# A change to a kernel

A Trainium2 kernel in raw Bass. Each change is traced through the code before it is run; then its result is given, and at the end why.

## The inputs

From the reference program:

~~~python
D_MODEL = 1024
BATCH = 1
SEQ = 512
DEPTH = 2
CHUNK = 64
Q_BLOCK = 128
PLE_DIM = 256
MIX_WIDTH = D_MODEL // 2
POOL_WINDOWS = (2, 4, 8, 16)
POOL_GROUPS = len(POOL_WINDOWS)
POOL_GROUP_DIM = MIX_WIDTH // POOL_GROUPS
CONV_WIDTH = 3
ATTN_HEADS = 4
ATTN_HEAD_DIM = MIX_WIDTH // (2 * ATTN_HEADS)
ATTN_V_DIM = 2 * ATTN_HEAD_DIM
ATTN_QK_WIDTH = ATTN_HEADS * 2 * ATTN_HEAD_DIM
ATTN_V_WIDTH = ATTN_HEADS * ATTN_V_DIM
N_BRANCHES = 3
D_IN = 4 * MIX_WIDTH + 2 * ATTN_QK_WIDTH + ATTN_V_WIDTH + N_BRANCHES * D_MODEL
D_FF = 4 * D_MODEL
EPS = 1e-6
NEG_INF = -1e30
GRID_W = 64
CTX_LEN = 256
N_EVEN = (DEPTH + 1) // 2
N_ODD = DEPTH // 2
N_MOD = 6
D_FF_2 = 4 * D_MODEL
HEAD_DIM = D_MODEL // 16
MLA_HEADS = 8
MLA_NOPE = HEAD_DIM
MLA_ROPE = HEAD_DIM // 2
MLA_V = HEAD_DIM
MLA_Q_LORA = 3 * D_MODEL // 8
MLA_KV_LORA = D_MODEL // 4
GQA_HEADS = 8
GQA_KV_HEADS = 2
GQA_DIM = HEAD_DIM
ATTN_IN = sum(ATTN_PARTS)
MIX_WIDTH_2 = MLA_HEADS * MLA_V + GQA_HEADS * GQA_DIM
def setup_inputs(seed=0):
    out = dict(first_inputs(seed))
    for name, value in second_inputs(seed + 1).items():
        if name != "x":
            out[name + "_2"] = value
    return out
def setup_inputs(seed=0):
    import zlib
    import numpy as np
    out = dict(_drawn_inputs(seed))
    spreads = {}
    factors = {'lam_q1': 4.707,
     'lam_q2': 3.337,
     'norm_ple_g': 3.513,
     'ctx_2': 7.004,
     'norm2_g_2': 8.0,
     'a_q_a_g_2': 8.0,
     'a_w_q_b_2': 5.865,
     'a_kv_a_g_2': 8.0,
     'a_q_norm_g_2': 33.458,
     'a_k_norm_g_2': 32.538,
     'h_f_freq_2': 25.332,
     'final_g_2': 2.736,
     'h_w_in_2': 3.159,
     'h_conv_w_2': 3.365,
     'h_conv_b_2': 8.0,
     'h_f_w1_2': 3.28,
     'h_f_w2_2': 3.31,
     'h_f_b2_2': 3.405,
     'h_f_w3_2': 3.234,
     'h_f_b3_2': 7.055,
     'h_f_w4_2': 3.024,
     'h_skip_2': 8.0,
     'h_w_out_2': 3.19}
    for name, (base, spread) in spreads.items():
        noise = np.random.default_rng([zlib.crc32(name.encode()), seed]).standard_normal(out[name].shape)
        drawn = base * np.exp(spread * noise) if base else spread * noise
        out[name] = jnp.asarray(drawn.astype(out[name].dtype))
    for name, factor in factors.items():
        out[name] = (out[name] * factor).astype(out[name].dtype)
    return out
~~~

## The kernel

This version passes the check below. Parts that the changes do not touch are left out, as marked.

~~~python
import math
from collections import deque
from contextlib import ExitStack
import numpy as np
import concourse.bass as bass
from concourse import mybir
F32 = mybir.dt.float32
FR = mybir.dt.float32r
ALU = mybir.AluOpType
ACT = mybir.ActivationFunctionType
AXX = mybir.AxisListType.X
S = 512
D = 1024
NC = 256
# ... lines 15 to 35 left out
    at, n = {}, 0
    for name, l, _, k in param_layout():
        at[(name, l)] = n
# ... lines 39 to 44 left out
    bd = np.zeros((128, 128))
# ... lines 46 to 66 left out
    row, col = (t // 64).astype(np.float32), (t % 64).astype(np.float32)
# ... lines 68 to 85 left out
    hi, lo = math.log(1e-2) / 0.3, math.log(1e-2) / 1.5
# ... lines 87 to 92 left out
class Engines:
# ... lines 94 to 96 left out
    def put(self, e, fn, after=(), mark=True, sem=None, by=1):
        sem = sem or e
        if mark:
            self.n[sem] = self.n.get(sem, 0) + by
        self.q[e].append((tuple(after), fn, sem if mark else None, by))
        return (sem, self.n.get(sem, 0))
    def run(self, e, eng, sems):
        seen = {}
        for after, fn, sem, by in self.q[e]:
# ... lines 106 to 109 left out
            for s, v in need.items():
                eng.wait_ge(sems[s], v)
# ... lines 112 to 115 left out
class Slots:
    def __init__(self, items):
        self.free = deque((i, ()) for i in items)
    def take(self):
        return self.free.popleft()
    def done(self, item, *marks):
        self.free.append((item, marks))
class Program:
    def __init__(self, plan, sizes_only):
        self.E = Engines()
# ... lines 126 to 129 left out
    def act(self, out, in_, func, after=(), **kw):
        return self.E.put("act", lambda e: e.activation(out, in_, func, **kw), after)
    def tt(self, out, a, b, op, after=(), eng="dve"):
        return self.E.put(eng, lambda e: e.tensor_tensor(out, a, b, op), after)
    def ts(self, out, a, s1, s2, op0, op1=None, after=(), eng="dve"):
        if op1 is None:
            return self.E.put(eng, lambda e: e.tensor_scalar(out, a, s1, None, op0), after)
        return self.E.put(eng, lambda e: e.tensor_scalar(out, a, s1, s2, op0, op1), after)
    def stt(self, out, a, s, b, op0, op1, after=()):
        return self.E.put("dve", lambda e: e.scalar_tensor_tensor(out=out, in0=a, scalar=s, in1=b, op0=op0, op1=op1),
                          after)
    def copy(self, out, in_, after=(), eng="dve"):
        return self.E.put(eng, lambda e: e.tensor_copy(out, in_), after)
    def memset(self, out, v, after=(), eng="dve"):
        return self.E.put(eng, lambda e: e.memset(out, v), after)
    def recip(self, out, in_, after=()):
        return self.E.put("dve", lambda e: e.reciprocal(out, in_), after)
    def dma(self, out, in_, sem, after=(), eng="sp"):
        return self.E.put(eng, lambda e: e.dma_start(out, in_() if callable(in_) else in_), after, sem=sem, by=16)
    def mm(self, out, items, after=(), start=True, stop=True):
        n = len(items)
        for i, (w, x, marks) in enumerate(items):
            a = tuple(marks) + (tuple(after) if i == 0 else ())
            def go(e, w=w, x=x, i=i):
                return e.matmul(out, w, x, start=(start and i == 0), stop=(stop and i == n - 1),
                                skip_group_check=True)
            r = self.E.put("pe", go, a, mark=(i == n - 1))
        return r
    def mm3(self, out, items, after=(), start=True, stop=True):
        flat = []
        for (wh, wl), (xh, xl), marks in items:
            flat += [(wh, xh, marks), (wh, xl, ()), (wl, xh, ())]
        return self.mm(out, flat, after, start, stop)
    def transpose(self, out, in_, after=()):
        return self.E.put("pe", lambda e: e.transpose(out, in_, self.ident), after)
    def split(self, dst, src, after=(), eng="act", sub="dve"):
# ... lines 166 to 171 left out
    def later(self, fn):
        self.pending.append(fn)
    def flush(self):
        fns, self.pending = self.pending, []
        for fn in fns:
            fn()
    def flush_all(self):
        while self.pending:
            self.flush()
    def chunk(self, pieces, split=True):
        i = len(self.record)
        p = max(x[2] for x in pieces)
        n = sum(x[-1] for x in pieces)
        assert n <= CH
        self.record.append((pieces, p, n, split))
        if self.dry:
            self.cur = i
            return self.staged(i, p, n, split)
        self.ahead()
        return self.stage.pop(i)
    def ahead(self):
        while self.next < min(len(self.record) + 1, len(self.plan)):
            _, p, n, split = self.plan[self.next]
# ... lines 195 to 198 left out
    def staged(self, i, p, n, split):
        r, free = self.raws.take()
# ... lines 201 to 216 left out
        def free(*marks):
            ring.done(slot, *marks)
            if not self.dry:
                self.ahead()
        c.free = free
        return c
    @staticmethod
    def piece(name, l, r0, kt, c0, nc, p=128):
        return (name, l, p, r0, kt, c0, nc, kt * nc)
class Chunk:
    pass
def allocate(nc, ctx):
    _, NP = param_columns()
    def sb(name, shape, dt=F32):
        return ctx.enter_context(nc.sbuf_tensor(name, shape, dt))
    return dict(
        Hs=sb("Hs", [128, 8, S]), UH=sb("UH", [128, 8, S], FR), UL=sb("UL", [128, 8, S], FR),
        raw=sb("raw", [128, NRAW * CH]), wh=sb("wh", [128, NSPLIT * CH], FR), wl=sb("wl", [128, NSPLIT * CH], FR),
        RH=sb("RH", [128, 8, S], FR), RL=sb("RL", [128, 8, S], FR), FA=sb("FA", [128, 14336]),
        SC=sb("SC", [128, 4, 528]), PB=sb("PB", [128, 2304]), PR=sb("PR", [128, NP]),
        CO=sb("CO", [128, sum(CWIDTH)]), ST=sb("ST", [128, 8, 8]), MOD=sb("MOD", [128, 2, 48, 2]),
        MC=sb("MC", [128, 24]), XS=sb("XS", [128, 32]),
        PS=ctx.enter_context(nc.psum_tensor("PS", [128, 8 * 512], F32)))
def build(nc, aps, bufs, ctx, plan, offset):
# ... lines 241 to 244 left out
    at, _ = param_columns()
    Hs, UH, UL, raw, wh, wl, RH, RL, FA, SC, PB, PR, CO, ST, MOD, MC, XS, PS = (bufs[n] for n in (
# ... lines 247 to 249 left out
    banks, scs, sts = Slots(range(8)), Slots(range(4)), Slots(range(8))
    g.wall = aps.get("wall")
    co, o = {}, 0
    for n, w in zip(CONSTS, CWIDTH):
        co[n] = CO[:, o:o + w]
        o += w
    g.ident = co["ident"]
    def col(name, l, j=0, p=128):
        c = at[(name, l)] + j
        return PR[0:p, c:c + 1]
    def bank(b, n=512, p=128):
        return PS[0:p, b * 512:b * 512 + n]
    def fa(o, n, p=128):
        return FA[0:p, o:o + n]
    def fat(o, k, n=512):
        return FA[:, o + k * n:o + (k + 1) * n]
    def sc(i, a=16, b=528, p=128):
        return SC[0:p, i, a:b]
    def U(k):
# ... lines 269 to 271 left out
    def piece(*a, **k):
        return g.piece(*a, **k)
    act, tt, ts, stt, mm, mm3 = g.act, g.tt, g.ts, g.stt, g.mm, g.mm3
    MUL, ADD, SUB, MAX = ALU.mult, ALU.add, ALU.subtract, ALU.max
    pr = (g.dma(PR[:, :], aps["params"], "ld_par", eng="act"), g.dma(CO[:, :], aps["consts"], "ld_con", eng="act"))
    hl = g.dma(Hs[:, :, :], aps["xT"].rearrange("(k p) s -> p k s", p=128), "ld_x", eng="act")
    hm = [(hl,) + pr] * 8
    def rstd(tiles, lhs, count, width=512, p=128):
        b, bf = banks.take()
        for k, (x, marks) in enumerate(tiles):
            q, qf = scs.take()
            a = act(sc(q, 16, 16 + width, p), x, ACT.Square, tuple(marks) + qf)
            m = mm(bank(b, width), [(lhs, sc(q, 16, 16 + width, p), (a,) + pr)], bf if k == 0 else (),
                   start=(k == 0), stop=(k == len(tiles) - 1))
            scs.done(q, m)
        r, rf = scs.take()
        v = sc(r, 16, 16 + width)
        t = ts(v, bank(b, width), 1.0 / count, EPS, MUL, ADD, (m,) + rf)
        banks.done(b, t)
        t = act(v, v, ACT.Sqrt, (t,))
        t = g.recip(v, v, (t,))
        return r, v, t
# ... lines 294 to 317 left out
    def norm_to(dst, src, marks, gcols, shift=None, free=(), width=512, ready=None):
# ... lines 319 to 336 left out
    def norm_h(gcols, shift=None, extra=()):
        return norm_to(U, lambda k: Hs[:, k, :], [m + tuple(extra) for m in hcur[0]], gcols, shift, ufree[0],
                       ready=ssq["rstd"])
    def head_norm(tiles, x, gcol, count, marks, k, width=512, then=None):
        (src, sm), = tiles
# ... lines 342 to 358 left out
    modm = {}
# ... lines 360 to 367 left out
        b, bf = banks.take()
# ... lines 369 to 381 left out
    def chunk8(name, l, c0, x, xm, use, r0=0, together=False):
        c = g.chunk([piece(name, l, r0, 8, c0, 256)])
        if together:
            bs = [banks.take() for _ in range(2)]
            for k in range(8):
                es = [mm3(bank(bs[m][0]), [(c.pair(256 * k + 128 * m), x(k), xm[k])], bs[m][1] + c.ready if k == 0 else (),
                          start=(k == 0), stop=(k == 7)) for m in range(2)]
            c.free(es[1])
            g.flush()
            for m in range(2):
                banks.done(bs[m][0], *use(m, bank(bs[m][0]), es[m]))
            return es[1]
        for m in range(2):
            b, bf = banks.take()
            e = mm3(bank(b), [(c.pair(256 * k + 128 * m), x(k), xm[k]) for k in range(8)], bf + c.ready)
            if m == 1:
                c.free(e)
            g.flush()
            banks.done(b, *use(m, bank(b), e))
# ... lines 401 to 404 left out
    def add_h(m, src, e, scale=None, last=True):
        if scale is None:
            t = tt(Hs[:, m, :], src, Hs[:, m, :], ADD, (e,) + tuple(hcur[0][m]))
        else:
            t = stt(Hs[:, m, :], src, scale, Hs[:, m, :], MUL, ADD, (e,) + tuple(hcur[0][m]))
        hcur[0] = [(t,) if k == m else x for k, x in enumerate(hcur[0])]
        if last:
            square_h(m, (t,))
        return t
    rfree = [()]
    ufree = [()]
    def mlp(um, up, down, l, scale=None):
        hid = [()] * 8
        for q in range(4):
            hm2 = [None] * 8
            for j in range(4):
                def use(m, src, e, j=j):
                    k = 2 * j + m
                    s, sf = scs.take()
                    a = act(sc(s), src, ACT.Relu, (e,) + sf)
                    t = tt(sc(s), src, sc(s), MUL, (a,))
                    d = g.split(R(k), sc(s), (t,) + tuple(hid[k]) + tuple(rfree[0]))
                    scs.done(s, d)
                    hm2[k] = (d,)
                    return (t,)
                last = chunk8(up, l, 1024 * q + 256 * j, U, um, use, together=(q == 0 and j == 0))
            rfree[0] = ()
            for j in range(4):
                def use(m, src, e, j=j):
                    k = 2 * j + m
                    return (add_h(k, src, e, None if scale is None else scale(k), last=(q == 3)),)
                e = chunk8(down, l, 256 * j, R, hm2, use, r0=1024 * q)
            hid = [(e,)] * 8
# ... lines 438 to 443 stand in the diff
        lam_init = 0.8 - 0.6 * math.exp(-0.3 * l)
        um = norm_h(lambda k: col("norm_mix_g", l, k))
        u_all = tuple(x for m in um for x in m)
        fence = famark[0]
        z = tt(XS[:, 16:18], PR[:, at[("lam_q1", l)]:at[("lam_q1", l)] + 2],
               PR[:, at[("lam_k1", l)]:at[("lam_k1", l)] + 2], MUL, pr + (sil,))
        b, bf = banks.take()
        e = mm(bank(b, 2), [(co["ones"], XS[:, 16:18], (z,))], bf)
        z = act(XS[:, 18:20], bank(b, 2), ACT.Exp, (e,))
        banks.done(b, z)
        z = tt(XS[:, 20:21], XS[:, 19:20], XS[:, 18:19], SUB, (z,))
        nlam = ts(XS[:, 20:21], XS[:, 20:21], -lam_init, None, ADD, None, (z,))
        subg = ts(XS[:, 21:22], col("sub_norm_g", l), 1.0 - lam_init, None, MUL, None, pr)
        qm, km = [None] * 4, [None] * 4
        for name, c0, base, marks in (("q_norm_g", 2048, LQ, qm), ("k_norm_g", 2560, LK, km)):
            for j in range(2):
                def use(m, src, e, j=j, name=name, base=base, marks=marks):
                    k = 2 * j + m
                    x = fat(base, k)
                    t = g.copy(x, src, (e,) + fence)
                    g.later(head_norm([(x, (t,))], x, col(name, l), 64, marks, k))
                    return (t,)
                chunk8("w_in", l, c0 + 256 * j, U, um, use, together=(c0 == 2048 and j == 0))
        mod_step()
        vm = []
        for j in range(2):
            c = g.chunk([piece("w_in", l, 0, 8, 3072 + 256 * j, 256)])
            for t in range(4):
                b, bf = banks.take()
                its = [((UH[:, k, 128 * t:128 * t + 128], UL[:, k, 128 * t:128 * t + 128]),
                        (c.h[:, 256 * k:256 * k + 256], c.l[:, 256 * k:256 * k + 256]), um[k]) for k in range(8)]
                e = mm3(bank(b, 256), its, bf + c.ready)
                g.flush()
                o = LV + 512 * t + 256 * j
                a = act(fa(o, 256), bank(b, 256), ACT.Copy, (e,) + fence)
                banks.done(b, a)
                vm.append(a)
            c.free(e)
        mod_step()
        pm = [None] * 4
        for j in range(2):
            def use(m, src, e, j=j):
                gi = 2 * j + m
                s, sf = scs.take()
                z0 = g.memset(sc(s, 0, 16), 0.0, sf)
                t = g.copy(sc(s), src, (e, z0) + sf)
                first = t
                orig = fat(LM, gi)
                t0 = act(orig, src, ACT.Copy, (e, first) + fence)
                cur = s
                for d in range(gi + 1):
# ... lines 495 to 499 left out
                    cur = n
# ... lines 501 to 510 left out
        for j in range(2):
            def use(m, src, e, j=j):
                a = act(fat(CX, 2 * j + m), src, ACT.Copy, (e,) + fence)
                cx[2 * j + m] = a
                return (a,)
            chunk8("w_in", l, 512 + 256 * j, U, um, use)
        for j in range(2):
            def use(m, src, e, j=j):
                k = 2 * j + m
                s, sf = scs.take()
                z0 = g.memset(sc(s, 0, 16), 0.0, sf)
                t = tt(sc(s), src, fat(CX, k), MUL, (e, cx[k], z0) + sf)
                ev = t
                y = fat(CV, k)
                t = ts(y, sc(s, 14, 526), col("conv_w", l, k), None, MUL, None, (t,) + fence)
                t = stt(y, sc(s, 15, 527), col("conv_w", l, 4 + k), y, MUL, ADD, (t,))
                t = stt(y, sc(s, 16, 528), col("conv_w", l, 8 + k), y, MUL, ADD, (t,))
                scs.done(s, t)
                cv[k] = t
                return (ev,)
# ... lines 531 to 533 left out
        for gi in range(4):
            b, bf = banks.take()
            e = mm(bank(b), [(c.raw[:, 128 * gi:128 * gi + 128], fat(LM, gi), pm[gi] + c.ready)], bf)
            s, sf = scs.take()
# ... lines 538 to 545 left out
        for j in range(2):
            def use(m, src, e, j=j):
                k = 2 * j + m
                s, sf = scs.take()
                t = tt(sc(s), src, fat(CV, k), MUL, (e, cv[k]) + sf)
                d = g.split(R(4 + k), sc(s), (t,) + rfree[0])
                scs.done(s, d)
                yb[k] = (d,)
                return (t,)
# ... lines 555 to 562 left out
        def branch(br, wn, y0, ym, j):
            gs = []
            def use(m, src, e):
                s, sf = scs.take()
                a = act(sc(s), src, ACT.Sigmoid, (e,) + sf)
                gs.append((s, a))
                return (a,)
# ... lines 570 to 588 left out
        def gate_c(j):
            def use(m, src, e):
                k = 2 * j + m
                a = act(fat(LG, k), src, ACT.Sigmoid, (e,) + conved)
                gm[k] = a
                return (a,)
# ... lines 595 to 604 left out
        def scores(h, q):
            nk = 128 * (q + 1)
            st, stf = sts.take()
            out = []
            for x in range(2):
                p0 = 64 * x
                b, bf = banks.take()
                qa = FA[p0:p0 + 64, LQ + 512 * h + 128 * q:LQ + 512 * h + 128 * q + 128]
                ka = FA[p0:p0 + 64, LK + 512 * h:LK + 512 * h + nk]
                e = mm(bank(b, nk), [(qa, ka, qm[h] + km[h])], bf)
                z = g.memset(PS[0:64, b * 512 + nk - 64:b * 512 + nk], NEG, (e,))
                mx, nm, sm = ST[:, st, 4 * x:4 * x + 1], ST[:, st, 4 * x + 1:4 * x + 2], ST[:, st, 4 * x + 2:4 * x + 3]
                t = g.E.put("dve", lambda e_, mx=mx, b=b: e_.reduce_max(mx, bank(b, nk), AXX), (z, e) + stf)
                t = ts(nm, mx, -0.125, None, MUL, None, (t,))
                i, pf = pbs.take()
# ... lines 620 to 635 left out
        def turn(h, q, i1, t):
# ... lines 637 to 642 left out
            s, sf = scs.take()
# ... lines 644 to 646 left out
        def values(h, q, s, a):
            if q == 0:
                ob[h] = banks.take()
            o, of = ob[h]
# ... lines 651 to 658 left out
        def head_out(h, e):
            o, _ = ob[h]
# ... lines 661 to 665 left out
            def go():
# ... lines 667 to 672 left out
                f = g.recip(v, v, (f,))
                f = stt(x, x, XS[:, 21:22], v, MUL, MUL, (f, subg))
                scs.done(q, f)
                yc[h] = (x, f)
            g.later(go)
        todo = [(h, q) for h in range(4) for q in range(4)]
        nxt = scores(*todo[0])
        turned = None
        for n, (h, q) in enumerate(todo):
            i1, t = combine(h, q, *nxt)
            if n + 1 < len(todo):
                nxt = scores(*todo[n + 1])
# ... lines 685 to 694 left out
        g.flush_all()
# ... lines 696 to 698 left out
        ul = seen["gate"]
        pbl = (e,)
        mod_step()
        mm_ = [None] * 8
        for j in range(4):
            c = g.chunk([piece("w_attn_out", l, 0, 4, 256 * j, 256)])
            for m in range(2):
                k = 2 * j + m
                b, bf = banks.take()
                e = mm3(bank(b), [(c.pair(256 * i + 128 * m), R(i), yc[i]) for i in range(4)], bf + c.ready)
                t = tt(fat(LG, k), bank(b), fat(LG, k), MUL, (e, gm[k]))
                banks.done(b, t)
                t = tt(fat(LM, k), fat(LM, k), fat(LG, k), ADD, (t,) + mg[k])
                d = g.split(U(k), fat(LM, k), (t, ul))
                mm_[k] = (d,)
            c.free(e)
        rfree[0] = (e,)
        famark[0] = (att_done,) + tuple(x for m in mm_ for x in m)
        for j in range(4):
            def use(m, src, e, j=j):
                return (add_h(2 * j + m, src, e),)
            e = chunk8("w_o", l, 256 * j, U, mm_, use)
        ufree[0] = (e,)
        mod_step()
        um = norm_h(lambda k: col("norm_mlp_g", l, k))
        mlp(um, "w_up", "w_down", l)
        pT = FA[:, 0:1024].rearrange("p (k s) -> p k s", k=2)
# ... lines 726 to 731 stand in the diff
                s, sf = scs.take()
                a = act(sc(s), src, ACT.Sigmoid, (e,) + sf)
                gs.append((s, a))
                return (a,)
            ul = chunk8("w_ple_gate", l, 256 * j, U, um, use)
            c = g.chunk([piece("w_ple_proj", l, 0, 2, 256 * j, 256)])
            for m in range(2):
                k = 2 * j + m
                b, bf = banks.take()
                e = mm3(bank(b), [(c.pair(256 * i + 128 * m), R(i), pp[i]) for i in range(2)], bf + c.ready)
                s, a = gs[m]
                t = tt(sc(s), bank(b), sc(s), MUL, (e, a))
                banks.done(b, t)
                t = tt(Hs[:, k, :], Hs[:, k, :], sc(s), ADD, (t,) + tuple(hcur[0][k]))
                scs.done(s, t)
                hcur[0] = [(t,) if x == k else y for x, y in enumerate(hcur[0])]
                square_h(k, (t,))
            c.free(e)
            if j % 2:
                mod_step()
        ufree[0] = (ul,)
        rfree[0] = (e,)
# ... lines 754 to 802 stand in the diff
            a = act(fa(PT + 1536 + 512 * (k0 + m), 512), src, ACT.Copy, (e,) + cdone)
            cqm[k0 + m] = a
            return (a,)
        return use
    chunk8(A, 0, 0, U, um, use_cq(0))
# ... lines 808 to 819 stand in the diff
        a = act(fa(GV + 128 * t, 128), bank(b, 128), ACT.Copy, (e,) + fence)
# ... lines 821 to 870 stand in the diff
            q, qf = scs.take()
            y = sc(q, 16, 16 + w)
            s2 = stt(y, fa(PT + 768 * k + o, w), col("a_kv_a_g_2", 0, k), v, MUL, MUL, (s,) + qf + kv0 + kv1)
            d = g.split(pairf(768 * k + o, w), y, (s2, cread))
            scs.done(q, d)
            lat.append(d)
        scs.done(r, s2)
    r, v, s = rstd([(fa(PT + 1536 + 512 * k, 512), (cqm[k],)) for k in range(3)], co["ones"], 384)
    for k in range(3):
        q, qf = scs.take()
        s2 = stt(sc(q), fa(PT + 1536 + 512 * k, 512), col("a_q_a_g_2", 0, k), v, MUL, MUL, (s, cqm[k]) + qf)
        d = g.split(pairf(1536 + 512 * k, 512), sc(q), (s2, cread))
        scs.done(q, d)
# ... lines 884 to 890 stand in the diff
    for t in range(6):
        b, bf = banks.take()
        e = mm3(bank(b), [(pairf(768 * k + 128 * t, 128), c.pair(512 * k, 512), lat) for k in range(2)],
                bf + c.ready)
        a = act(fat(VM, t), bank(b), ACT.Copy, (e,) + fence)
        banks.done(b, a)
# ... lines 897 to 902 stand in the diff
        held[b] = f
# ... lines 904 to 1031 stand in the diff
    for j in range(4):
        def use(m, src, e, j=j):
            return (add_h(2 * j + m, src, e, gt(2 * j + m)),)
        e = chunk8("a_w_out_2", 0, 256 * j, U, [om[k] for k in range(8)], use)
    ufree[0] = (e,)
    def half_mlp(l):
        t, gc, sh, gt = modcols(l, "norm2_g_2", 3)
        um = norm_h(gc, sh, (t,))
        mlp(um, "mlp_w1_2", "mlp_w2_2", l, gt)
    half_mlp(0)
    X1, X2, VV, KK = 0, 4096, 8192, 12288
    fence = famark[0]
    c = g.chunk([("feats", None, 17, 0, 1, 0, 512, 512), ("h_f_w1_2", 0, 17, 0, 1, 0, 64, 64)], split=False)
    fm = PB[0:17, 0:512]
    f1 = g.copy(fm, c.raw[0:17, 0:512], c.ready + pbl)
    f2 = g.copy(PB[0:17, 1536:1600], c.raw[0:17, 512:576], c.ready + pbl)
    c.free(f1, f2)
    c = g.chunk([("h_f_w2_2", 0, 64, 0, 1, 0, 64, 64), ("h_f_w3_2", 0, 64, 0, 1, 0, 64, 64)], split=False)
    f3 = g.copy(PB[0:64, 1600:1728], c.raw[0:64, 0:128], c.ready + pbl)
    c.free(f3)
    x, w, xk = fm, PB[0:17, 1536:1600], (f1, f2)
    K1, K2, K3 = 6.28125, 0.0019340515136718750, 1.2555261113698463e-06
    MAGIC = 12582912.0
    for n in range(3):
        b, bf = banks.take()
        e = mm(bank(b, 512, 64), [(w, x, tuple(xk) + (f3,))], bf)
        y = PB[0:64, 512:1024] if n % 2 == 0 else PB[0:64, 0:512]
        kk = PB[0:64, 1024:1536]
        t = ts(y, bank(b, 512, 64), col(f"h_f_b{n + 1}_2", 0, 0, 64), col("h_f_freq_2", 0, n, 64), ADD, MUL,
               (e,) + pr)
        banks.done(b, t)
        t = ts(kk, y, 1.0 / TWO_PI, MAGIC, MUL, ADD, (t,))
        t = ts(kk, kk, MAGIC, None, SUB, None, (t,))
        for kc in (K1, K2, K3):
            t = stt(y, kk, -kc, y, MUL, ADD, (t,))
        t = ts(y, y, 3.1415925, -3.1415925, ALU.min, MAX, (t,))
# ... lines 1068 to 1070 left out
    t, gc, sh, gt = modcols(1, "norm1_g_2", 0)
    um = norm_to(U, lambda k: Hs[:, k, :], [m + (t,) for m in hcur[0]], gc, sh, free=ufree[0])
    zm = [None] * 24
    for j in range(12):
        def use(m, src, e, j=j):
            k = 2 * j + m
            s, sf = scs.take()
            z0 = g.memset(sc(s, 0, 8), 0.0, sf)
            z1 = g.memset(sc(s, 520, 528), 0.0, sf)
            a = act(sc(s, 8, 520), src, ACT.Copy, (e,) + sf)
            y = fat(X1, k)
            t = ts(y, sc(s, 7, 519), col("h_conv_w_2", 0, k), col("h_conv_b_2", 0, k), MUL, ADD,
                   (a, z0, z1) + fence)
            t = stt(y, sc(s, 8, 520), col("h_conv_w_2", 0, 24 + k), y, MUL, ADD, (t,))
            t = stt(y, sc(s, 9, 521), col("h_conv_w_2", 0, 48 + k), y, MUL, ADD, (t,))
            scs.done(s, t)
            zm[k] = (t,)
            return (a,)
        uread = chunk8("h_w_in_2", 0, 256 * j, U, um, use)
# ... lines 1090 to 1094 left out
    for hf in range(2):
        for od in range(2):
# ... lines 1097 to 1102 left out
            for t4 in range(4):
                win = cwin.raw[:, 512 * t4:512 * t4 + 512]
                sl = []
                for d in range(2):
# ... lines 1107 to 1109 left out
                    s, sf = scs.take()
# ... lines 1111 to 1155 left out
            def inverse(f, c, ym):
                for ct in range(4):
                    o, of = ib[ct]
# ... lines 1159 to 1206 left out
            for ct in range(4):
                k = 4 * hf + ct
                o, _ = ib[ct]
                s, sf = scs.take()
# ... lines 1211 to 1217 left out
    om = []
    for k in range(8):
        om.append((g.split(U(k), fat(VV, k), vmk[k] + hfree),))
    famark[0] = tuple(x for m in om for x in m)
    rfree[0] = (e,)
    for j in range(4):
        def use(m, src, e, j=j):
            return (add_h(2 * j + m, src, e, gt(2 * j + m)),)
# ... lines 1226 to 1236 left out
    sems = {n: ctx.enter_context(nc.semaphore(f"s_{n}")) for n in g.E.n}
    block = ctx.enter_context(nc.Block())
    @block.sync
    def _(eng):
        g.E.run("sp", eng, sems)
        eng.wait_ge(sems["st_out"], last[1])
    @block.tensor
    def _(eng):
        g.E.run("pe", eng, sems)
    @block.scalar
    def _(eng):
        g.E.run("act", eng, sems)
    @block.vector
    def _(eng):
        g.E.run("dve", eng, sems)
    @block.gpsimd
    def _(eng):
        g.E.run("pool", eng, sems)
def kernel(**inputs):
# ... lines 1256 to 1286 left out
    aps = {n: nc.dram_tensor("in_" + n, list(a.shape), _mybir.dt.float32, kind="ExternalInput").ap()
           for n, a in arrays.items()}
    aps["out"] = nc.dram_tensor("outT", [D, S], _mybir.dt.float32, kind="ExternalOutput").ap()
# ... lines 1290 to 1293 left out
    for _, p, w, _ in plan:
# ... lines 1295 to 1297 left out
    for off, (pieces, p, w, _) in zip(offset, plan):
        dst = wall[off:off + p * w].reshape(p, w)
        at = 0
        for name, l, pp, r0, kt, c0, ncol, width in pieces:
# ... lines 1302 to 1306 left out
    aps["wall"] = nc.dram_tensor("in_wall", [n], _mybir.dt.float32, kind="ExternalInput").ap()
# ... lines 1308 to 1311 left out
~~~

## The check

Each version is built for the chip and then run in the instruction-level simulator with its race detector on. The run must end, and the outputs must be finite and agree with the reference within bounds. A version can fail by a data race, a semaphore race, a deadlock, NaN or inf, wrong values, a read of memory that it has not written, or a refusal by the build. The simulator fills memory that was never written with NaN and refuses most reads of bytes that still belong to an earlier tile.

## Change 1, to the kernel above

~~~diff
--- before.py
+++ after.py
@@ -438,6 +438,29 @@
             mod_step()
         ufree[0] = (last,)
         rfree[0] = (e,)
+    def modcols(l, norm, sec):
+        n0 = at[(norm, l)]
+        w = MC[:, 0:8]
+        t = stt(w, MOD[:, l, 8 * sec + 8:8 * sec + 16, 0], 1.0, PR[:, n0:n0 + 8], ADD, MUL, (modm[l],))
+        return (t, lambda k: MC[:, k:k + 1], lambda k: MOD[:, l, 8 * sec + k, 0:1],
+                lambda k: MOD[:, l, 8 * sec + 16 + k, 0:1])
+    VM, KG, GV, GQ, KM, QM, PT, TM = 0, 3072, 4608, 5376, 7424, 8960, 9984, 13056
+    TG = QM
+    RHf, RLf = RH[:, :, :].rearrange("p a b -> p (a b)"), RL[:, :, :].rearrange("p a b -> p (a b)")
+    def pairf(o, n):
+        return (RHf[:, o:o + n], RLf[:, o:o + n])
+    def C(k):
+        return pairf(1024 + NC * k, NC)
+    def context(fence, free):
+        g.dma(fa(TG, 1024), aps["ropeG"], "ld_c", fence)
+        g.dma(fa(TM, 1024), aps["ropeM"], "ld_c", fence)
+        cd = g.dma(fa(PT, 2048).rearrange("p (k s) -> p k s", k=8), aps["ctxT"].rearrange("(k p) s -> p k s", p=128),
+                   "ld_c", fence)
+        n0 = at[("norm1_g_2", 0)]
+        t = stt(MC[:, 8:16], MOD[:, 0, 8:16, 1], 1.0, PR[:, n0:n0 + 8], ADD, MUL, (modm[0],))
+        cm = norm_to(C, lambda k: fa(PT + NC * k, NC), [(cd, t)] * 8,
+                     lambda k: MC[:, 8 + k:9 + k], lambda k: MOD[:, 0, k, 1:2], free=free, width=NC)
+        return cd, cm
     LQ, LK, LV, LM, LG = 0, 2048, 4096, 6144, 10240
     famark = [()]
     for l in range(2):
@@ -726,6 +749,8 @@
         pd = g.dma(pT, aps["pT"][l].rearrange("(k p) s -> p k s", p=128), "ld_p", famark[0])
         um = norm_h(lambda k: col("norm_ple_g", l, k))
         pp = [(g.split(R(k), FA[:, 512 * k:512 * k + 512], (pd,) + rfree[0]),) for k in range(2)]
+        if l == 1:
+            cd, cm = context(famark[0], rfree[0])
         for j in range(4):
             gs = []
             def use(m, src, e):
@@ -754,49 +779,67 @@
         famark[0] = famark[0] + (pp[0][0], pp[1][0], e)
     while mods:
         mod_step()
-    def modcols(l, norm, sec):
-        n0 = at[(norm, l)]
-        w = MC[:, 0:8]
-        t = stt(w, MOD[:, l, 8 * sec + 8:8 * sec + 16, 0], 1.0, PR[:, n0:n0 + 8], ADD, MUL, (modm[l],))
-        return (t, lambda k: MC[:, k:k + 1], lambda k: MOD[:, l, 8 * sec + k, 0:1],
-                lambda k: MOD[:, l, 8 * sec + 16 + k, 0:1])
-    VM, KG, GV, GQ, KM, QM, PT, TM = 0, 3072, 4608, 5376, 7424, 8960, 9984, 13056
-    TG = QM
-    fence = famark[0]
-    tgm = g.dma(fa(TG, 1024), aps["ropeG"], "ld_p", fence)
-    tmm = g.dma(fa(TM, 1024), aps["ropeM"], "ld_p", fence)
-    cd = g.dma(fa(PT, 2048).rearrange("p (k s) -> p k s", k=8), aps["ctxT"].rearrange("(k p) s -> p k s", p=128),
-               "ld_p", fence)
-    tgm = tmm = cd
     t, gc, sh, gt = modcols(0, "norm1_g_2", 0)
     um = norm_h(gc, sh, (t,))
-    n0 = at[("norm1_g_2", 0)]
-    t = stt(MC[:, 8:16], MOD[:, 0, 8:16, 1], 1.0, PR[:, n0:n0 + 8], ADD, MUL, (modm[0],))
-    cm = norm_to(lambda k: (RH[:, k, 0:NC], RL[:, k, 0:NC]), lambda k: fa(PT + NC * k, NC), [(cd, t)] * 8,
-                 lambda k: MC[:, 8 + k:9 + k], lambda k: MOD[:, 0, k, 1:2], free=rfree[0], width=NC)
     cdone = tuple(x for m in cm for x in m)
-    def C(k):
-        return (RH[:, k, 0:NC], RL[:, k, 0:NC])
+    fence = famark[0] + (cd,)
+    tgm = tmm = cd
     A = "a_w_in_2"
     def both(c, o, dst, rows=128, extra=(), stride=256):
         b, bf = banks.take()
         e = mm3(bank(b, NC), [(c.pair(stride * k + o), C(k), cm[k]) for k in range(8)], bf + c.ready)
+        g.flush()
         a = act(dst[0:rows, 0:NC], bank(b, NC, rows), ACT.Copy, (e,) + tuple(extra))
         banks.done(b, a)
         b, bf = banks.take()
         e = mm3(bank(b), [(c.pair(stride * k + o), U(k), um[k]) for k in range(8)], bf + c.ready)
+        g.flush()
         d = act(dst[0:rows, NC:NC + S], bank(b, 512, rows), ACT.Copy, (e,) + tuple(extra))
         banks.done(b, d)
         return e, (a, d)
+    cosG, sinG = fa(TG, 512), fa(TG + 512, 512)
+    cosM, sinM = fa(TM, 512, 96), fa(TM + 512, 512, 96)
+    def rope(x, p, rotm, ctab, stab, after):
+        b, bf = banks.take()
+        e = mm(bank(b, 512, p), [(co[rotm][0:p, 0:p], x, tuple(after) + pr)], bf)
+        s, sf = scs.take()
+        t = tt(sc(s, 16, 528, p), bank(b, 512, p), stab, MUL, (e,) + sf)
+        banks.done(b, t)
+        u = tt(x, x, ctab, MUL, (e,) + tuple(after), eng="pool")
+        v = tt(x, x, sc(s, 16, 528, p), ADD, (t, u))
+        scs.done(s, v)
+        return v
+    gqm = [None] * 4
+    def gq_rope(k):
+        gqm[k] = rope(fat(GQ, k), 128, "rotG", cosG, sinG, gqm[k] + (tgm,))
+    for j in range(2):
+        def use(m, src, e, j=j):
+            k = 2 * j + m
+            x = fat(GQ, k)
+            a = act(x, src, ACT.Copy, (e,) + fence)
+            g.later(head_norm([(x, (a,))], x, col("a_q_norm_g_2", 0), 64, gqm, k,
+                              then=lambda: g.later(lambda: gq_rope(k))))
+            return (a,)
+        chunk8(A, 0, 672 + 256 * j, U, um, use, together=(j == 0))
     c = g.chunk([piece(A, 0, k * 128, 1, a, n) for k in range(8)
                  for a, n in ((1184, 128), (1184, 64), (640, 32), (1184, 32))])
     _, gk = both(c, 0, fa(KG, 768), extra=fence)
     e, kr = both(c, 128, fa(KM, 768), 96, extra=fence)
     c.free(e)
+    kx = [None, None]
+    gkr = {}
+    def gk_rope():
+        gkr["m"] = rope(fa(KG + 256, 512), 128, "rotG", cosG, sinG, kx[1] + (tgm,))
+    for i, (o, w) in enumerate(((0, 256), (256, 512))):
+        x = fa(KG + o, w)
+        g.later(head_norm([(x, gk)], x, col("a_k_norm_g_2", 0), 64, kx, i, w,
+                          then=None if i == 0 else lambda: g.later(gk_rope)))
     c = g.chunk([piece(A, 0, 0, 8, 384, 256)])
     e, kv0 = both(c, 0, fa(PT, 768), extra=cdone)
     e, kv1 = both(c, 128, fa(PT + 768, 768), extra=cdone)
     c.free(e)
+    krr = rope(fa(KM + 256, 512, 96), 96, "rotM", cosM, sinM, kr + (tmm,))
+    kr2 = g.copy(FA[64:96, KM + 768:KM + 1536], FA[64:96, KM:KM + 768], (krr,) + kr)
     cqm = [None] * 3
     def use_cq(k0):
         def use(m, src, e):
@@ -808,12 +851,14 @@
     c = g.chunk([piece(A, 0, k * 128, 1, a, 128) for k in range(8) for a in (256, 1312)])
     b, bf = banks.take()
     e = mm3(bank(b), [(c.pair(256 * k), U(k), um[k]) for k in range(8)], bf + c.ready)
+    g.flush_all()
     banks.done(b, *use_cq(2)(0, bank(b), e))
     gvm = []
     for t in range(6):
         def X(k, t=t):
             if t < 2:
-                return (RH[:, k, 128 * t:128 * t + 128], RL[:, k, 128 * t:128 * t + 128])
+                h, lo = C(k)
+                return (h[:, 128 * t:128 * t + 128], lo[:, 128 * t:128 * t + 128])
             return (UH[:, k, 128 * t - 256:128 * t - 128], UL[:, k, 128 * t - 256:128 * t - 128])
         b, bf = banks.take()
         e = mm3(bank(b, 128), [(X(k), c.pair(256 * k + 128), cm[k] + um[k]) for k in range(8)], bf)
@@ -821,50 +866,11 @@
         banks.done(b, a)
         gvm.append(a)
     c.free(e)
-    cread = e
-    gqm = [None] * 4
-    for j in range(2):
-        def use(m, src, e, j=j):
-            a = act(fat(GQ, 2 * j + m), src, ACT.Copy, (e,) + fence)
-            gqm[2 * j + m] = a
-            return (a,)
-        uread = chunk8(A, 0, 672 + 256 * j, U, um, use)
-    def rope(x, p, rotm, ctab, stab, after):
-        b, bf = banks.take()
-        e = mm(bank(b, 512, p), [(co[rotm][0:p, 0:p], x, tuple(after) + pr)], bf)
-        s, sf = scs.take()
-        t = tt(sc(s, 16, 528, p), bank(b, 512, p), stab, MUL, (e,) + sf)
-        banks.done(b, t)
-        u = tt(x, x, ctab, MUL, (e,) + tuple(after))
-        v = tt(x, x, sc(s, 16, 528, p), ADD, (t, u))
-        scs.done(s, v)
-        return v
-    cosG, sinG = fa(TG, 512), fa(TG + 512, 512)
-    cosM, sinM = fa(TM, 512, 96), fa(TM + 512, 512, 96)
-    for k in range(4):
-        x = fat(GQ, k)
-        r, v, s = rstd([(x, (gqm[k],))], co["bd"], 64)
-        s = stt(x, x, col("a_q_norm_g_2", 0), v, MUL, MUL, (s, gqm[k]))
-        scs.done(r, s)
-        gqm[k] = rope(x, 128, "rotG", cosG, sinG, (s, tgm))
-    kx = []
-    for o, w in ((0, 256), (256, 512)):
-        x = fa(KG + o, w)
-        r, v, s = rstd([(x, gk)], co["bd"], 64, w)
-        s = stt(x, x, col("a_k_norm_g_2", 0), v, MUL, MUL, (s,) + gk)
-        scs.done(r, s)
-        kx.append(s)
-    gkm = rope(fa(KG + 256, 512), 128, "rotG", cosG, sinG, (kx[1], tgm))
-    tg_read = gkm
-    gkm = (g.copy(FA[0:64, KG + 768:KG + 1536], FA[64:128, KG:KG + 768], (gkm, kx[0])),
-           g.copy(FA[64:128, KG + 768:KG + 1536], FA[0:64, KG:KG + 768], (gkm, kx[0])))
-    krr = rope(fa(KM + 256, 512, 96), 96, "rotM", cosM, sinM, kr + (tmm,))
-    kr2 = g.copy(FA[64:96, KM + 768:KM + 1536], FA[64:96, KM:KM + 768], (krr,) + kr)
+    cread = uread = e
+    tg_read = gkr["m"]
+    gkm = (g.copy(FA[0:64, KG + 768:KG + 1536], FA[64:128, KG:KG + 768], (tg_read,) + kx[0]),
+           g.copy(FA[64:128, KG + 768:KG + 1536], FA[0:64, KG:KG + 768], (tg_read,) + kx[0]))
     lat = []
-    kvp = [[None] * 2, [None] * 2]
-    RHf, RLf = RH[:, :, :].rearrange("p a b -> p (a b)"), RL[:, :, :].rearrange("p a b -> p (a b)")
-    def pairf(o, n):
-        return (RHf[:, o:o + n], RLf[:, o:o + n])
     for wi, (o, w) in enumerate(((0, 256), (256, 512))):
         r, v, s = rstd([(fa(PT + o, w), kv0), (fa(PT + 768 + o, w), kv1)], co["ones"], 256, w)
         for k in range(2):
@@ -884,7 +890,6 @@
         lat.append(d)
     scs.done(r, s2)
     lat = tuple(lat)
-    latread = lat
     B = "a_w_kv_b_2"
     c = g.chunk([piece(B, 0, 128 * k, 1, 128 * h + 64, 64) for k in range(2) for h in range(8)])
     vmm = []
@@ -897,6 +902,35 @@
         vmm.append(a)
     c.free(e)
     vmm = tuple(vmm)
+    MS = 1.0 / math.sqrt(96.0)
+    qkm = {}
+    def latent_head(h, part, free):
+        x = h % 2
+        if part == 0:
+            qkm[h] = []
+            c = qkm["c"] = g.chunk([piece("a_w_q_b_2", 0, 0, 3, 96 * h, 96), piece(B, 0, 0, 2, 128 * h, 128)])
+            for o, w in ((0, 256), (256, 512)):
+                b, bf = banks.take()
+                e = mm3(bank(b, w), [(c.pair(288 + 128 * k), pairf(768 * k + o, w), lat) for k in range(2)],
+                        bf + c.ready)
+                a = act(FA[0:64, KM + 768 * x + o:KM + 768 * x + o + w], bank(b, w, 64), ACT.Copy,
+                        (e, krr, kr2) + free)
+                banks.done(b, a)
+                qkm[h].append(a)
+        elif part == 1:
+            c = qkm["c"]
+            b, bf = banks.take()
+            e = mm3(bank(b, 512, 96), [(c.pair(96 * k, 96), pairf(1536 + 512 * k, 512), lat) for k in range(3)],
+                    bf + c.ready)
+            c.free(e)
+            a = act(fa(QM + 512 * x, 512, 96), bank(b, 512, 96), ACT.Copy, (e, tg_read) + free)
+            banks.done(b, a)
+            qkm["q"] = a
+        elif part == 2:
+            qkm[h].append(rope(fa(QM + 512 * x, 512, 96), 96, "rotM", cosM, sinM, (qkm["q"], tmm)))
+    for h in range(2):
+        for part in range(3):
+            latent_head(h, part, ())
     held = {}
     while banks.free:
         b, f = banks.take()
@@ -904,128 +938,119 @@
     spairs = Slots([])
     for b in (0, 2):
         spairs.done(b, *(held[b] + held[b + 1]))
-    tpairs = Slots([])
-    tpairs.done(4, *(held[4] + held[5]))
-    banks.done(6, *held[6])
-    banks.done(7, *held[7])
-    P3 = Slots([])
+    for b in range(4, 8):
+        banks.done(b, *held[b])
+    P3, PT4 = Slots([]), Slots([])
     for i in range(3):
         P3.done(i, *pbl)
+    for i in range(4):
+        PT4.done(i, *lat)
     def p3(i):
         return PB[:, 768 * i:768 * i + 768]
-    ptread = [latread]
-    def s_block(qap, kap, scale, marks):
-        st, stf = sts.take()
-        b, bf = spairs.take()
-        mm(PS[:, 512 * b:512 * b + 512], [(qap, kap[:, 0:512], marks)], bf)
-        e = mm(PS[:, 512 * b + 512:512 * b + 768], [(qap, kap[:, 512:768], marks)])
-        src = PS[:, 512 * b:512 * b + 768]
-        mx, nm, sm = ST[:, st, 0:1], ST[:, st, 1:2], ST[:, st, 2:3]
-        t = g.E.put("dve", lambda e_: e_.reduce_max(mx, src, AXX), (e,) + stf)
+    def operands(h, q):
+        if h < 8:
+            x = h % 2
+            return (FA[0:96, QM + 512 * x + 128 * q:QM + 512 * x + 128 * q + 128],
+                    FA[0:96, KM + 768 * x:KM + 768 * x + 768], MS, tuple(qkm[h]) + (krr, kr2),
+                    lambda k: FA[:, VM + 512 * k + 64 * h:VM + 512 * k + 64 * h + 64], vmm)
+        n = h - 8
+        kvh, p0 = n // 4, 64 * (n % 2)
+        src = KG if p0 == 64 * kvh else KG + 768
+        o = GQ + 512 * (n // 2) + 128 * q
+        return (FA[p0:p0 + 64, o:o + 128], FA[p0:p0 + 64, src:src + 768], 0.125, (gqm[n // 2],) + gkm + kx[0],
+                lambda k: FA[:, GV + 128 * k + 64 * kvh:GV + 128 * k + 64 * kvh + 64], tuple(gvm))
+    blocks = [(h, q) for h in range(16) for q in range(4)]
+    bs = [{} for _ in blocks]
+    obank, om = {}, {}
+    def b_scores(i):
+        z = bs[i]
+        qa, ka, _, marks, _, _ = operands(*blocks[i])
+        z["b"], bf = spairs.take()
+        b = z["b"]
+        mm(PS[:, 512 * b:512 * b + 512], [(qa, ka[:, 0:512], marks)], bf)
+        z["s"] = mm(PS[:, 512 * b + 512:512 * b + 768], [(qa, ka[:, 512:768], marks)])
+    def b_exp(i):
+        z = bs[i]
+        scale = operands(*blocks[i])[2]
+        z["st"], stf = sts.take()
+        src = PS[:, 512 * z["b"]:512 * z["b"] + 768]
+        mx, nm, sm = (ST[:, z["st"], n:n + 1] for n in range(3))
+        t = g.E.put("dve", lambda e_: e_.reduce_max(mx, src, AXX), (z["s"],) + stf)
         t = ts(nm, mx, -scale, None, MUL, None, (t,))
-        i, pf = P3.take()
-        a = act(p3(i), src, ACT.Exp, (t,) + pf, bias=nm, scale=scale, accum_out=sm)
-        spairs.done(b, a)
-        return st, i, a
-    def f_block(q, st, i, a, ptm):
-        rr = ST[:, st, 3:4]
-        t = g.recip(rr, ST[:, st, 2:3], (a,))
-        t = ts(p3(i), p3(i), rr, None, MUL, None, (t,))
-        sts.done(st, t)
-        b, bf = tpairs.take()
-        for k in range(6):
-            e = g.transpose(PS[:, 512 * b + 128 * k:512 * b + 128 * k + 128], p3(i)[:, 128 * k:128 * k + 128],
-                            (t,) + bf)
-        P3.done(i, e)
-        src = PS[:, 512 * b:512 * b + 768].rearrange("p (k s) -> p k s", k=6)
-        dst = fa(PT, 3072).rearrange("p (k s) -> p k s", k=6)[:, :, 128 * q:128 * q + 128]
-        if q % 2:
-            t = act(dst, src, ACT.Copy, (e,) + ptread[0])
-        else:
-            t = g.copy(dst, src, (e,) + ptread[0])
-        tpairs.done(b, t)
-        ptm.append(t)
-    obank = {}
-    om = {}
-    oread = []
-    def pv(head, vap, vmarks, ptm):
-        p, x = divmod(head, 2)
-        if x == 0:
+        z["p"], pf = P3.take()
+        z["e"] = act(p3(z["p"]), src, ACT.Exp, (t,) + pf, bias=nm, scale=scale, accum_out=sm)
+        spairs.done(z["b"], z["e"])
+    def b_scale(i):
+        z = bs[i]
+        rr = ST[:, z["st"], 3:4]
+        t = g.recip(rr, ST[:, z["st"], 2:3], (z["e"],))
+        z["n"] = ts(p3(z["p"]), p3(z["p"]), rr, None, MUL, None, (t,))
+        sts.done(z["st"], z["n"])
+    def b_turn(i):
+        z = bs[i]
+        z["t"], bb = [], []
+        pt, ptf = PT4.take()
+        z["pt"] = pt
+        for x in range(2):
+            b, bf = banks.take()
+            for k in range(3):
+                e = g.transpose(bank(b)[:, 128 * k:128 * k + 128],
+                                p3(z["p"])[:, 384 * x + 128 * k:384 * x + 128 * k + 128], (z["n"],) + bf)
+            bb.append((b, e))
+        P3.done(z["p"], e)
+        z["bb"], z["ptf"] = bb, ptf
+    def b_evict(i):
+        z = bs[i]
+        for x, (b, e) in enumerate(z["bb"]):
+            dst = fa(PT + 768 * z["pt"] + 384 * x, 384)
+            if x == 0:
+                t = act(dst, bank(b, 384), ACT.Copy, (e,) + z["ptf"])
+            else:
+                t = g.copy(dst, bank(b, 384), (e,) + z["ptf"])
+            banks.done(b, t)
+            z["t"].append(t)
+    def b_values(i):
+        z = bs[i]
+        h, q = blocks[i]
+        _, _, _, _, vap, vmarks = operands(h, q)
+        p, x = divmod(h, 2)
+        if x == 0 and q == 0:
             obank[p] = banks.take()
         o, of = obank[p]
-        e = mm(PS[64 * x:64 * x + 64, 512 * o:512 * o + 512],
-               [(vap(k), fat(PT, k), tuple(vmarks) + tuple(ptm)) for k in range(6)], of)
-        ptread[0] = (e,)
-        if x == 1:
+        pt = fa(PT + 768 * z["pt"], 768)
+        e = mm(PS[64 * x:64 * x + 64, 512 * o + 128 * q:512 * o + 128 * q + 128],
+               [(vap(k), pt[:, 128 * k:128 * k + 128], tuple(vmarks) + tuple(z["t"])) for k in range(6)], of)
+        PT4.done(z["pt"], e)
+        if x == 1 and q == 3:
             d = g.split(U(p), bank(o), (e, uread))
             banks.done(o, d)
             om[p] = (d,)
         return e
-    def heads(hs):
-        todo = [(n, q) for n in range(len(hs)) for q in range(4)]
-        def sblk(n, q):
-            _, qa, ka, scale, mk, _, _ = hs[n]
-            return s_block(qa(q), ka, scale, mk)
-        nxt = sblk(*todo[0])
-        ptm = []
-        for i, (n, q) in enumerate(todo):
-            cur = nxt
-            if i + 1 < len(todo):
-                nxt = sblk(*todo[i + 1])
-            f_block(q, *cur, ptm)
-            if q == 3:
-                e = pv(hs[n][0], hs[n][5], hs[n][6], ptm)
-                ptm = []
-        return e
-    MS = 1.0 / math.sqrt(96.0)
-    qfree = (tg_read,)
-    kfree = (krr, kr2)
-    for pr_ in range(4):
-        c = g.chunk([piece("a_w_q_b_2", 0, 0, 3, 192 * pr_, 192)]
-                    + [piece(B, 0, 128 * k, 1, 128 * (2 * pr_ + x), 64) for k in range(2) for x in range(2)])
-        mk = []
-        b, bf = banks.take()
-        for o, w in ((0, 256), (256, 512)):
-            e = mm3(bank(b, w), [(c.pair(576 + 128 * k), pairf(768 * k + o, w), lat) for k in range(2)],
-                    bf + c.ready)
-            a = tuple(act(FA[0:64, KM + 768 * x + o:KM + 768 * x + o + w], PS[64 * x:64 * x + 64, 512 * b:512 * b + w],
-                          ACT.Copy, (e,) + kfree) for x in range(2))
-            mk += list(a)
-            banks.done(b, *a)
-            b, bf = banks.take()
-        banks.free.appendleft((b, bf))
-        for x in range(2):
-            b, bf = banks.take()
-            e = mm3(bank(b, 512, 96), [((c.h[:, 192 * k + 96 * x:192 * k + 96 * x + 96],
-                                         c.l[:, 192 * k + 96 * x:192 * k + 96 * x + 96]),
-                                        pairf(1536 + 512 * k, 512), lat) for k in range(3)], bf + c.ready)
-            qx = fa(QM + 512 * x, 512, 96)
-            a = act(qx, bank(b, 512, 96), ACT.Copy, (e,) + qfree)
-            banks.done(b, a)
-            mk.append(rope(qx, 96, "rotM", cosM, sinM, (a, tmm)))
-        c.free(e)
-        hs = []
-        for x in range(2):
-            h = 2 * pr_ + x
-            hs.append((h, lambda q, x=x: FA[0:96, QM + 512 * x + 128 * q:QM + 512 * x + 128 * q + 128],
-                       FA[0:96, KM + 768 * x:KM + 768 * x + 768], MS, tuple(mk) + (krr, kr2),
-                       lambda k, h=h: FA[:, VM + 512 * k + 64 * h:VM + 512 * k + 64 * h + 64], vmm))
-        e = heads(hs)
-        qfree = kfree = (e,)
-    hs = []
-    for h in range(8):
-        kvh, p0 = h // 4, 64 * (h % 2)
-        src = KG if p0 == 64 * kvh else KG + 768
-        hs.append((8 + h, lambda q, h=h, p0=p0: FA[p0:p0 + 64, GQ + 512 * (h // 2) + 128 * q:
-                                                    GQ + 512 * (h // 2) + 128 * q + 128],
-                   FA[p0:p0 + 64, src:src + 768], 0.125, (gqm[h // 2],) + gkm,
-                   lambda k, kvh=kvh: FA[:, GV + 128 * k + 64 * kvh:GV + 128 * k + 64 * kvh + 64], tuple(gvm)))
-    e = heads(hs)
-    att_e = e
-    for sl in (spairs, tpairs):
-        for b, f in list(sl.free):
-            banks.done(b, *f)
-            banks.done(b + 1, *f)
+    n = len(blocks)
+    for i in range(2):
+        b_scores(i)
+        b_exp(i)
+    b_scale(0)
+    for i in range(n + 1):
+        if i + 2 < n:
+            b_scores(i + 2)
+        if i + 1 < n:
+            b_scale(i + 1)
+        if i < n:
+            b_turn(i)
+        if i + 2 < n:
+            b_exp(i + 2)
+        if i < n:
+            b_evict(i)
+        if i:
+            e = b_values(i - 1)
+        if i + 2 < n:
+            h, q = blocks[i + 2]
+            if 1 <= h < 7 and q < 3:
+                latent_head(h + 1, q, (bs[4 * h - 1]["s"],))
+    for b, f in list(spairs.free):
+        banks.done(b, *f)
+        banks.done(b + 1, *f)
     rfree[0] = (e,)
     famark[0] = (e,)
     pbl = (e,)
~~~

### Trace

1. Hunks in order.
 - `modcols`, the FA offsets, `pairf` and a new `C(k)` move before the layer loop. `C` now sits at flat columns 1024+256k of RH/RL. A new `context` issues three DMAs on `ld_c` and runs the context norm.
 - In the PLE part of layer 1, `context(famark[0], rfree[0])` is called.
 - The projections are reordered. GQ comes first with deferred `head_norm` and rope, `both` flushes, KG norm and rope are deferred, and rope's `u` goes to pool.
 - `gvm` reads through `C(k)`; `cread = uread = e`.
 - `latent_head` builds one head's K and Q in three parts, in slot h%2 of KM/QM.
 - Attention becomes a software pipeline over 64 blocks: `spairs` on banks 0-3, the `banks` ring on 4-7, `P3` with 3 slots, `PT4` with 4 slots of 768 columns at PT.

2. Does `context` overwrite anything live in FA? It writes TG 8960..9984, PT 9984..12032 and TM 13056..14080. The live PLE data is `pT`, columns 0..1024. The older LM (6144..8192) and LG (10240 up) contents are guarded by `famark[0] = (att_done,) + tuple(x for m in mm_ for x in m)`, on which all three DMAs wait. The regions are disjoint from pT.

3. Does `C` collide with the PLE operands in RH/RL? `pp` splits into R(0), R(1), flat 0..1023; C(0) is 1024..1279 and C(7) is 2816..3071. The MLP's reads of those columns are covered by `free=rfree[0]`, the last down-projection matmul. The next writers of R are the latent splits: 768k+o for k<2 covers 0..1535, then 1536+512k up to 3071. They wait `cread`, the last `gvm` matmul; every matmul on C precedes it on PE, and PE matmuls complete in program order by the Trainium skill's TensorE page. R(0), R(1) were read by the PLE matmuls, earlier on PE.

4. `ld_c` carries three DMAs in flight together, +16 each. The Trainium skill's DMA page warns that partial counts prove nothing. `cd` is the third mark, value 48, the full sum, and `tgm = tmm = cd`, so nobody waits on 16 or 32. These marks suffice for all three transfers.

5. `modm[0]` is now needed inside layer 1, before `while mods`. Who sets it is in lines left out, and so is the number of steps per `mod_step`. The printed lines do not decide whether the key exists by then. The visible calls are several per layer, so layer 0's modulation plausibly is complete; this remains an open risk.

6. Deferred norms. For j=0, `together=True`, the flush comes before both uses, leaving go0 and go1 pending. At j=1 the first flush runs them and queues two ropes; use k=2 adds another. The next flush runs ropes 0 and 1 and go2, and use k=3 adds go3. In the first `both`, flushes run rope2, go3, then rope3. `k` is local to each `use`, so the lambdas bind correctly. The two KG entries run at the first flush of the kv chunk, `gk_rope` at the next, and `g.flush_all()` empties the list before `gkr["m"]` is read. The body of `head_norm` is left out; its `marks` entries are tuples, since `qm[h] + km[h]` is used so. `gqm[k] + (tgm,)` and `kx[1] + (tgm,)` fit that, and after rope `gqm[k]` is a single mark, wrapped as `(gqm[n // 2],)`.

7. Rope on pool: `u` reads and writes x and reads ctab, all SBUF, so the rule against PSUM on GpSimd is kept. It waits `e` (the matmul that read x) and `after`. `t` on dve reads PSUM and stab. `v` waits `(t, u)`. No other access to x lies between `u` and `v`.

8. TG equals QM. `latent_head` part 1 writes QM after `tg_read`, the gk rope's `v`. Could a gq rope's `u` still read cosG? `v` waits on the pool count of the gk `u`, generated after all four gq ropes. That count needs every earlier pool increment, and their `t` precede on dve's FIFO.

9. PT reuse: `both` writes PT..PT+1535 after `cdone`; cq writes PT+1536..+3071 after `cdone`. PT4 slots cover PT..PT+3071, and 9984+3072 = 13056 is exactly TM, so the rope table survives. Their first use waits `lat`, whose splits follow each `stt` reading PT.

10. Latent operands: the chunk holds 3·96+2·128 = 544 columns. Weight offsets 96k and 288+128k match `piece` layouts; columns 64..127 of the second part give V rows, and only rows 0..63 are evicted. KM rows 64..95 hold the rotated key in both slots through `krr` and `kr2`, both awaited.

11. Latent schedule: heads 0 and 1 are built beforehand. At i=2, block 4 = (1,0) builds head 2 part 0 into slot 0, waiting `bs[3]["s"]`, head 0's last score matmul. Parts 1 and 2 come at blocks 5 and 6; block 8 is scored at i=6. In the middle, block 16 = (4,0) builds head 5, waiting `bs[15]`. Last, block 26 = (6,2) finishes head 7, before block 28. The chunk is taken in part 0 and freed in part 1, with none between.

12. Slots. P3: exps 0 and 1 hold two; i=0 turn(0) returns slot 0, exp(2) takes slot 2; i=1 turn(1) returns one before exp(3). Never empty. spairs: scores(2) waits exp(0) on pair 0. PT4: turn(4) takes the slot returned by values(0) in iteration 1. Ring 4-7: at most two transpose banks plus one `obank`; the latent parts run after eviction and take one at a time. At i=8, evict(8) frees before values(7) returns the output bank, so never empty. At i=64 only values(63) runs.

13. Output bank: each (x,q) group writes 64 partitions × 128 columns with start set. By the PSUM page that clears bits of the bank × quadrants, not data. Groups run one after another on PE, each complete before the next, so cleared bits harm no open sum. The split waits the last group's `e` and `uread`. All 512 columns and both halves are written first.

14. Values order: PT slot column 384x+128k is key tile 3x+k, and `pt[:, 128*k]` for k=0..5 meets VM/GV tile k, context tiles first on both sides. The evicting act and dve read different banks.

15. Tail: `e` of block 63 is the last PE read of FA, PB and R. Rope's dve and pool reads were awaited by score matmuls, so `famark`, `rfree` and `pbl` hold. spairs returns banks 0-3 with their exp marks.

16. No fault was found in the printed lines. The riskiest new access is the QM/KM slot rewrite during attention, closed by `(bs[4 * h - 1]["s"],)`; the C/R overlap closes with `cread`. The residual doubt is the unseen `modm[0]` timing and `head_norm`'s body. The forecast is a pass.

Verdict before the run: it passes the check (chance of passing: 83 in 100).

### Result

The version passed the check.

## Why change 1 passed

A near version failed with a semaphore race:

~~~text
SemaphoreRace: DVE (I-23222) waits for semaphore $109 s_ld_p >= 32, which can be met by SP (I-621) (incremented it to 32) and also by SP (I-624) (incremented it to 80): on hardware the wait may pass after either.
~~~

From that version to this one:

~~~diff
--- before.py
+++ after.py
@@ -453,8 +453,8 @@
         return pairf(1024 + NC * k, NC)
     def context(fence, free):
-        g.dma(fa(TG, 1024), aps["ropeG"], "ld_p", fence)
-        g.dma(fa(TM, 1024), aps["ropeM"], "ld_p", fence)
+        g.dma(fa(TG, 1024), aps["ropeG"], "ld_c", fence)
+        g.dma(fa(TM, 1024), aps["ropeM"], "ld_c", fence)
         cd = g.dma(fa(PT, 2048).rearrange("p (k s) -> p k s", k=8), aps["ctxT"].rearrange("(k p) s -> p k s", p=128),
-                   "ld_p", fence)
+                   "ld_c", fence)
         n0 = at[("norm1_g_2", 0)]
         t = stt(MC[:, 8:16], MOD[:, 0, 8:16, 1], 1.0, PR[:, n0:n0 + 8], ADD, MUL, (modm[0],))
~~~

The riskiest point is `context(famark[0], rfree[0])` inside the layer-1 PLE part. Its three loads wait only on `famark[0]`, the same fence as `pd`, so nothing orders them after `pd` lands or after the split of `pT` has waited.

In the near version they also used "ld_p". `pd` counts 16 in layer 0 and 32 in layer 1; three more additions of 16 give 48, 64 and 80. The message prints those ends: a DVE wait for `s_ld_p >= 32`, met by SP I-621 at 32 and by SP I-624 at 80. The wait is likely the `sub="dve"` half of `g.split(R(k), FA[:, 512 * k:512 * k + 512], (pd,) + rfree[0])`; the message names no buffer.

The rule is in the message and on the Trainium skill's DMA page: with DMAs in flight on one semaphore, a later one's engine completions can fill an earlier one's count, so `pT` could be read stale.

Here all three context loads name `"ld_c"`, so 32 on `ld_p` can come only from the two `pd` loads. On `ld_c`, `return cd, cm` and `tgm = tmm = cd` make every printed wait ask for 48, the full sum, which no subset can reach.

On a chip. No chip run of this version is shown, and a pass in the simulator leaves that open.

The trace in hindsight. Step 4 decided part of it: 3 × 16 = 48 on `ld_c`, and no printed wait asks for less. It never compared `ld_c` with `pd`'s `ld_p`, where the near version broke, so that risk stayed unexamined.

Step 2 is false in "LM (6144..8192)": `fat(LM, k)` runs over k = 0..7 in the merge, so LM spans 6144..10240 and overlaps TG and the start of PT. Its fence still covers this, since `famark[0]` holds every `mm_` split.

Steps 5 and 6 rested on left-out lines (`modm`, the body of `head_norm`). The pass settles that `modm[0]` existed when `context` was built, and, in the simulator, that the deferred norms gave usable marks.

To carry over. When a change moves DMA loads earlier, list every other load on the same semaphore that may be in flight and every wait below the full sum; each such wait must be raised to the full sum, as `tgm = tmm = cd` does on `ld_c`, or needs its own semaphore, or the later loads must be ordered after that wait or after the completion of the loads it counts.
